# A change to a kernel

A Trainium2 kernel in raw Bass. Each change is traced through the code before it is run; then its result is given, and at the end why.

## The inputs

From the reference program:

~~~python
D_MODEL = 1024
BATCH = 1
SEQ = 512
DEPTH = 2
DA_HEADS = 4
DA_QK_DIM = 64
DA_V_DIM = 2 * DA_QK_DIM
DA_ROT_DIM = DA_QK_DIM // 4
ROPE_THETA = 500000.0
Q_BLOCK = 128
RET_HEADS = 4
RET_QK_DIM = 32
RET_V_DIM = 2 * RET_QK_DIM
RET_THETA = 10000.0
RET_CHUNK = 128
POOL_GROUPS = 4
POOL_DIM = 64
POOL_WINDOWS = (2, 4, 8, 16)
DA_WIDTH = DA_HEADS * DA_V_DIM
RET_WIDTH = RET_HEADS * RET_V_DIM
POOL_WIDTH = POOL_GROUPS * POOL_DIM
MIX_WIDTH = DA_WIDTH + RET_WIDTH + POOL_WIDTH
SPLIT_SIZES = (DA_HEADS * 2 * DA_QK_DIM, DA_HEADS * 2 * DA_QK_DIM, DA_WIDTH,
               RET_HEADS * RET_QK_DIM, RET_HEADS * RET_QK_DIM, RET_WIDTH, RET_WIDTH,
               POOL_WIDTH)
IN_WIDTH = 2560
D_FF = 2816
CONV_WIDTH = 3
EPS = 1e-6
N_META = 16
GRID_W = 64
GLA_HEADS = 4
GLA_DK = 64
GLA_DV = 128
GLA_KEY = GLA_HEADS * GLA_DK
GLA_VAL = GLA_HEADS * GLA_DV
GLA_RANK = 16
GLA_TAU = 16.0
CHUNK = 64
ATT_HEADS = 8
ATT_KV_HEADS = 2
HEAD_DIM = 64
ATT_Q = ATT_HEADS * HEAD_DIM
def setup_inputs(seed=0):
    out = dict(first_inputs(seed))
    for name, value in second_inputs(seed + 1).items():
        if name != "x":
            out[name + "_2"] = value
    return out
def setup_inputs(seed=0):
    import zlib
    import numpy as np
    out = dict(_drawn_inputs(seed))
    spreads = {}
    factors = {'meta_tokens_2': 3.312,
     'norm_gains_2': 4.562,
     'gla_b2_2': 5.688,
     'gla_gn_2': 8.0,
     'q_norm_2': 8.0,
     'k_norm_2': 8.0,
     'b_merge_2': 8.0,
     'final_norm_2': 2.731}
    for name, (base, spread) in spreads.items():
        noise = np.random.default_rng([zlib.crc32(name.encode()), seed]).standard_normal(out[name].shape)
        drawn = base * np.exp(spread * noise) if base else spread * noise
        out[name] = __import__('jax').numpy.asarray(drawn.astype(out[name].dtype))
    for name, factor in factors.items():
        out[name] = (out[name] * factor).astype(out[name].dtype)
    return out
~~~

## The kernel

This version passes the check below. Parts that the changes do not touch are left out, as marked.

~~~python
import math
from contextlib import ExitStack, contextmanager
import numpy as np
import concourse.bass as bass
from concourse import mybir
F32 = mybir.dt.float32
F32R = mybir.dt.float32r
ALU = mybir.AluOpType
ACT = mybir.ActivationFunctionType
AX_X = mybir.AxisListType.X
P = 128
D = 1024
KT = D // P
SEQ = 512
META = 16
TALL = SEQ + META
HALF = TALL // 2
LAYERS = 2
# ... lines 19 to 21 left out
SW = KT * P
# ... lines 23 to 46 left out
HEADS2 = 8
STEPS2 = HEADS2 * 5
# ... lines 49 to 81 left out
            sums.append(("c22", n))
            if n < b:
                gates.append(("p1", n + 1))
            sums += [("ug1", n), ("c12", n)]
            gates.append(("g2", n))
        sums.append(("ug2", b))
    return {k: i + 1 for i, k in enumerate(sums)}, {k: i + 1 for i, k in enumerate(gates)}
SUM_AT, GATE_AT = pair_steps()
def half_order():
    order = [("q", h) for h in range(4)]
    for s in range(5 * HEADS2):
        if s % 5:
            order.append(("max", s))
        if s % 5 == 2 and s // 5 >= 4:
# ... lines 96 to 101 stand in the diff
    def up(self, k=1):
        self.n += k
        return self.now()
    def now(self):
        v = self.n
        for reg, per in self.loops:
            v = reg * per + v
        return v
SETTLED = []
def settle(eng):
    eng.sem_inc(SETTLED[0], 1)
@contextmanager
def loop(eng, trips, events):
    starts = [t.n for t, _ in events]
# ... lines 116 to 126 left out
def build(nc, weights, params1, params2, consts1, consts2, tables1, tables2, x_in, meta_in, fnorm, out, stop=None):
    with ExitStack() as ctx:
# ... lines 129 to 134 left out
        whi = [sb(f"w_hi{i}", [P, SW], F32R) for i in range(2)]
        wlo = [sb(f"w_lo{i}", [P, SW], F32R) for i in range(2)]
        xh = sb("x_hi", [P, KT, TALL], F32R)
        xl = sb("x_lo", [P, KT, TALL], F32R)
# ... lines 139 to 153 left out
            U = sb("up", [P, TALL], F32, c)
# ... lines 155 to 228 left out
        mh, ml = xh, xl
        E1, E2 = sq[:, 0, :], sq[:, 1, :]
        RI2 = (rY, ss)
# ... lines 232 to 235 left out
        def view(bank_pair, T, n=P):
            return bank_pair[0:n, 0, 0:T] if T == SEQ else bank_pair[0:n, :, 0:HALF]
        def like(ap, T):
            return ap if T == SEQ else ap.rearrange("p (h t) -> p h t", h=2)
# ... lines 240 to 251 left out
        def gain1(norm, m, after=0):
            k = 32 * (now_layer[0] + after) + 8 * norm + m
# ... lines 254 to 261 left out
        xh_ready, xl_ready = sem("xh_ready"), sem("xl_ready")
# ... lines 263 to 313 left out
        half_ready = sem("half_ready")
        t2_full, p2_ready, phi_ready, plo_ready, pv2_done = (sem("t2_full"), sem("p2_ready"), sem("phi_ready"),
                                                            sem("plo_ready"), sem("pv2_done"))
        ln2_ready, ri2_ready, on2_ready, mh2_ready, ml2_ready = (sem("ln2_ready"), sem("ri2_ready"), sem("on2_ready"),
                                                                sem("mh2_ready"), sem("ml2_ready"))
# ... lines 319 to 371 left out
        def halves_by(h):
            return max(HALF_AT["q", h], HALF_AT["max", 5 * h + 4])
        eps_c, one_c = eps_one[:, 0:1], eps_one[:, 1:2]
        now_layer = [0]
        def at(per_layer, k):
            return now_layer[0] * per_layer + k
        def run_layers(layer1, layer2):
            for layer in (layer1, layer2):
                for i in range(LAYERS):
                    now_layer[0] = i
# ... lines 382 to 384 left out
        def _(sp):
# ... lines 386 to 400 left out
            def strips(first, count, ahead=0):
                if count >= 2:
                    with sp.Fori(0, count // 2) as j:
                        for a in range(2):
                            p = (first + a) % 2
                            sp.wait_ge(lo_ready, first + 2 * j + (a + 1))
                            sp.dma_start(stage[p][:, :], weights[first + 2 * j + (2 + a + ahead)]).then_inc(staged[p], 16)
                if count % 2:
                    s = first + count - 1
                    sp.wait_ge(lo_ready, s + 1)
                    sp.dma_start(stage[s % 2][:, :], weights[s + 2 + ahead]).then_inc(staged[s % 2], 16)
            def ffn2_strips(q, first, w0):
                p0 = first % 2
# ... lines 414 to 422 left out
                for k in range(2):
                    sp.wait_ge(lo_ready, first + k + 1)
# ... lines 425 to 429 left out
                for k in range(2):
                    sp.wait_ge(lo_ready, first + k + 3)
# ... lines 432 to 465 left out
            for i in range(LAYERS):
                now_layer[0] = i
                first = i * LAYER1
                strips(first, 10)
                for h in range(4):
                    lse_rows(h, 0)
                    strips(first + 10 + 3 * h, 1)
                    lse_rows(h, 1)
                    if h < 3:
                        strips(first + 11 + 3 * h, 2)
                strips(first + 20, LAYER1 - 20)
            for i in range(LAYERS):
                now_layer[0] = i
                first, w0 = LAYERS * LAYER1 + i * ORD2, LAYERS * LAYER1 + i * LAYER2
                ffn2_strips(2 * i, first, w0)
                first, w0 = first + 4, w0 + FFN2
# ... lines 482 to 484 left out
                strips(first, IN2, w0 - first)
                strips(first + IN2, MERGE2 + KT, w0 - first)
                ffn2_strips(2 * i + 1, first + IN2 + MERGE2 + KT, w0 + IN2 + MERGE2 + KT)
# ... lines 488 to 492 left out
        def _(act):
# ... lines 494 to 503 left out
            def split_hi():
# ... lines 505 to 508 left out
                nc.scalar.copy(whi[p][:, :], stage[p][:, :]).then_inc(hi_ready, 1)
            def wait_evacuated(k=1):
                act.wait_ge(evacuated, ev.up(k))
            def inverse_rms(dst, src, sem_, tally):
                chain(nc.scalar.activation(dst, src, ACT.Ln, bias=eps_c[0:dst.shape[0], :]))
# ... lines 514 to 517 left out
            def x_square(m, T):
                if m >= 2:
                    act.wait_ge(stats_full, stats.now() + m - 1)
                nc.scalar.activation(sq[:, m % 2, 0:T], xs(m, T), ACT.Square).then_inc(xsq_ready, 1)
            def x_scale(T):
                act.wait_ge(stats_full, stats.up(KT))
                inverse_rms(like(rB[:, 0:T], T), M[:, 1, :] if T == SEQ else view(M[:, 0:2, :], T), r_ready, yr)
            def norm_in(norm, updated):
                for m in range(KT):
# ... lines 527 to 530 left out
                    nc.scalar.activation(xh[:, m, 0:SEQ], xs(m, SEQ), ACT.Copy, scale=gain1(norm, m)).then_inc(xh_ready, 1)
# ... lines 532 to 536 left out
            def y_square(c):
                act.wait_ge(strip_done, free.now() + 1)
                if c >= 2:
                    act.wait_ge(ss_added, yss.now() + c - 1)
# ... lines 541 to 546 left out
            def fold(c, g=None):
                n = folds[0]
                if g is not None:
                    nc.scalar.activation(xh[:, c, :], x[:, c, :], ACT.Copy, scale=g).then_inc(xh_ready, 1)
# ... lines 551 to 555 left out
            def token_scale():
                act.wait_ge(stats_full, stats.up())
                inverse_rms(like(rB[:, 0:TALL], TALL), view(M[:, 0:2, :], TALL), r_ready, yr)
            def hi_of(dst, src, scale=1.0):
                nc.scalar.activation(dst, src, ACT.Copy, scale=scale).then_inc(mh_ready, 1)
            def mixer1():
# ... lines 562 to 572 left out
                def ret_inverse(m):
                    act.wait_ge(rvar_full, at(2, m + 1))
                    nc.scalar.activation(VR[:, 2 * m:2 * m + 2, :].rearrange("p a b -> p (a b)"), M[:, 3, :], ACT.Ln,
# ... lines 576 to 602 left out
                def log_sum(h, m):
                    act.wait_ge(s1_exp, at(32, 8 * h + 4 * m + 4))
                    c = slice(4 * m, 4 * m + 4)
                    nc.scalar.activation(SM1[:, h % 2, c], SM1[:, h % 2, c], ACT.Ln).then_inc(ls1_ready, 1)
# ... lines 607 to 615 left out
                def out_inverse(h):
                    act.wait_ge(o1_var, at(4, h + 1))
                    nc.scalar.activation(sq[:, h % 2, 0:SEQ], M[:, 3, :], ACT.Ln, bias=eps_c).then_inc(o1_ln, 1)
# ... lines 619 to 623 left out
                act.wait_ge(param_in, prm.up((48, 32)[now_layer[0]]))
# ... lines 625 to 710 left out
                act.wait_ge(evacuated, ev.now())
                for h in range(2):
                    act.wait_ge(o1_norm, at(4, h + 1))
                    hi_of(xh[:, h, 0:SEQ], PV[:, h, :])
                act.wait_ge(pool_full, at(2, 1))
                hi_of(xh[:, 6, 0:SEQ], s1_bank(0), gain(C_PSC, 0))
                two(probs, 3, 6)
                act.wait_ge(pool_full, at(2, 2))
                hi_of(xh[:, 7, 0:SEQ], s1_bank(1), gain(C_PSC, 1))
                act.wait_ge(o1_norm, at(4, 3))
                hi_of(xh[:, 2, 0:SEQ], PV[:, 2, :])
# ... lines 722 to 725 left out
                for m in range(2):
                    act.wait_ge(gated_ready, at(2, m + 1))
                    hi_of(xh[:, 4 + m, 0:SEQ], PR[:, 2 + m, :], 0.5)
                out_inverse(3)
                act.wait_ge(o1_norm, at(4, 4))
                hi_of(xh[:, 3, 0:SEQ], PV[:, 3, :])
            def conv_up(m, half, ahead=False):
# ... lines 733 to 736 left out
                if half == 1:
                    act.wait_ge(ff_ready, ffr.now())
# ... lines 739 to 754 left out
            def layer1():
                norm_in(0, now_layer[0] > 0)
# ... lines 757 to 774 left out
                if now_layer[0] == LAYERS - 1:
# ... lines 776 to 785 left out
            def ffn2(q, gains=None):
                first, base, nxt = free.now() - 3, NB2 * q, [0]
                p0 = first % 2
                def hi_block():
# ... lines 790 to 794 left out
                    if i < 4:
                        act.wait_ge(strip_done, first + (3, 6)[i // 2])
# ... lines 797 to 799 left out
                    nc.scalar.copy(half_of(whi, i, p0)[:, 0:block_width(i)], src).then_inc(blk_hi, 1)
                def x_hi(i):
                    act.wait_ge(xn_made, KT * q + i + 1)
                    nc.scalar.copy(xh[:, ORDER8[i], :], XN[:, ORDER8[i], :]).then_inc(xh_ready, 1)
                def t_hi(a):
                    act.wait_ge(pool_sum, t_count(q, a + 1))
                    nc.scalar.copy(TH[:, a, :, :], TS[:, a, :, :]).then_inc(xh_ready, 1)
                def f_hi(n):
                    nc.scalar.copy(F2[n % SLOTS_F][0][:, :], US[:, :]).then_inc(fh_ready, 1)
                def plain_gate(n):
                    act.wait_ge(strip_done, first + 2 * n + 3)
                    nc.scalar.activation(like(GS[:, :], TALL), view(M[:, 2:4, :] if n else acc[0], TALL), ACT.Silu).then_inc(evacuated, 1)
# ... lines 812 to 896 left out
            def mixer2(T=TALL):
# ... lines 898 to 902 left out
                def gate_log(t):
                    n = TILES2[t][1]
                    nc.scalar.activation(LG[0:n, t, :], LG[0:n, t, :], ACT.Ln, bias=one_c[0:n, :]).then_inc(lnz_ready, 1)
# ... lines 906 to 925 left out
                def inverse(i):
# ... lines 927 to 929 left out
                    nc.scalar.activation(like(QR[i % 2], T), view(acc[1], T), ACT.Ln, bias=eps_c).then_inc(q_ln, 1)
# ... lines 931 to 936 left out
                def g_inverse(h):
                    r = QD[:, h, :]
                    act.wait_ge(g_ms, at(4, h + 1))
                    nc.scalar.activation(like(r, T), view(acc[1], T), ACT.Ln, bias=eps_c).then_inc(g_ln, 1)
# ... lines 941 to 974 left out
                act.wait_ge(evacuated, ev.now() + 10)
# ... lines 976 to 978 left out
                act.wait_ge(evacuated, ev.now() + 11)
# ... lines 980 to 983 left out
                act.wait_ge(evacuated, ev.now() + 12)
# ... lines 985 to 988 left out
                act.wait_ge(evacuated, ev.now() + 13)
# ... lines 990 to 993 left out
                act.wait_ge(evacuated, ev.now() + 14)
# ... lines 995 to 1034 left out
                split_hi()
                ev.up(IN2)
            def attention2(T=TALL):
                def g_hi(h):
                    nc.scalar.activation(mh[:, h, :], QKO[:, h, :], ACT.Copy, scale=0.5).then_inc(gh_ready, 1)
                def probs(n):
                    t = n % 5
                    nk = TILES2[t][1]
                    act.wait_ge(t2_full, at(STEPS2, n + 1))
                    if n >= 3:
                        act.wait_ge(plo_ready, at(STEPS2, n - 2))
                    nc.scalar.activation(like(PF[0:nk, n % 3, :], T), view(acc[1], T, nk), ACT.Exp,
                                         scale=0.125).then_inc(p2_ready, 1)
                    act.wait_ge(p2_ready, at(STEPS2, n + 1))
# ... lines 1049 to 1061 stand in the diff
                    act.wait_ge(on2_ready, at(HEADS2, 2 * j + 2))
                    nc.scalar.copy(mh[:, 4 + j, :], sq[:, j % 2, :]).then_inc(mh2_ready, 1)
                act.wait_ge(g_out, at(4, 4))
# ... lines 1065 to 1071 stand in the diff
                        g_hi(2)
# ... lines 1073 to 1082 stand in the diff
                for c in range(KT):
                    for g in range(2):
                        nc.scalar.activation(GT[:, 2 * c + g, :], GT[:, 2 * c + g, :], ACT.Tanh, scale=0.5,
                                             bias=gain(G_BM + 8 * g, c)).then_inc(gate_act, 1)
                    if c == 0:
                        act.wait_ge(ml2_ready, at(4, 4))
                    split_hi()
                    wait_evacuated()
                    act.wait_ge(prod_ready, prod.up())
                    nc.scalar.activation(yh[:, c, :], T0[:, :], ACT.Copy, scale=0.5).then_inc(fh_ready, 1)
            def layer2():
                i = now_layer[0]
                third_hi()
                if i:
# ... lines 1097 to 1122 left out
        def _(dve):
            hi, free, data, lo_n, ev = Tally(), Tally(), Tally(2), Tally(), Tally(2)
            xhr, xlr, rr, ysc, steps = Tally(), Tally(), Tally(1), Tally(), Tally()
# ... lines 1126 to 1134 left out
            def split_lo():
# ... lines 1136 to 1139 left out
                nc.vector.tensor_tensor(wlo[p][:, :], stage[p][:, :], whi[p][:, :].bitcast(F32),
# ... lines 1141 to 1145 left out
            def evacuate(dst, T):
                a = wait_accumulated()
                link(nc.vector.tensor_tensor(like(dst, T), view(a, T), like(rB[:, 0:T], T), ALU.mult), evacuated, ev)
            def wait_r():
                dve.wait_ge(r_ready, rr.up())
            def scaled(Y, post):
                nc.vector.scalar_tensor_tensor(Y, Y, post, rY[:, 0:SEQ], ALU.mult, ALU.mult).then_inc(y_scaled, 1)
            def added(Y, m):
                dve.wait_ge(y_scaled, ysc.up())
                nc.vector.tensor_tensor(xs(m, SEQ), xs(m, SEQ), Y, ALU.add).then_inc(x_ready, 1)
            def x_rest(m, pre):
                dve.wait_ge(xh_ready, xhr.up())
                xlr.up()
                nc.vector.scalar_tensor_tensor(xl[:, m, 0:SEQ], xs(m, SEQ), pre, xh[:, m, 0:SEQ].bitcast(F32),
# ... lines 1160 to 1172 stand in the diff
                    dst = (PR[:, 0, :], PR[:, 1, :])[j] if j < 2 else PQ[:, (j - 2) % 4, :]
                    dve.wait_ge(rot_full, at(10, j + 1))
                    if j:
                        dve.wait_ge(roped, at(10, j))
                    nc.vector.tensor_tensor(RS[:, :], M[:, 3, :], tb1[:, (tab + 1) * SEQ:(tab + 2) * SEQ],
                                            ALU.mult).then_inc(sin_ready, 1)
                    dve.wait_ge(sin_ready, at(10, j + 1))
                    dve.wait_ge(cos_ready, at(10, j + 1))
                    if j:
                        nc.vector.tensor_tensor(dst, RC[:, j % 2, :], RS[:, :], ALU.add).then_inc(roped, 1)
                    else:
                        dve.wait_ge(causal_ready, at(2, 2))
                        for h in range(4):
                            r = slice(32 * h, 32 * h + 32)
# ... lines 1187 to 1276 left out
                def part_lo(k, dst, src, part, scale=None):
                    dve.wait_ge(mh_ready, at(8, k + 1))
                    if scale is None:
# ... lines 1280 to 1288 left out
                dve.wait_ge(param_in, prm.up((48, 32)[now_layer[0]]))
# ... lines 1290 to 1427 left out
                part_lo(0, xl[:, 0, 0:SEQ], PV[:, 0, :], xh[:, 0, 0:SEQ].bitcast(F32))
                two(probs_lo, 3, 6)
                part_lo(1, xl[:, 1, 0:SEQ], PV[:, 1, :], xh[:, 1, 0:SEQ].bitcast(F32))
                head_out(3)
                for m in range(2):
                    part_lo(2 + m, xl[:, 6 + m, 0:SEQ], s1_bank(m), xh[:, 6 + m, 0:SEQ].bitcast(F32), gain(C_PSC, m))
                part_lo(4, xl[:, 2, 0:SEQ], PV[:, 2, :], xh[:, 2, 0:SEQ].bitcast(F32))
                ret_gate(0)
                ret_gate(1)
                for m in range(2):
                    part_lo(5 + m, xl[:, 4 + m, 0:SEQ], PR[:, 2 + m, :], xh[:, 4 + m, 0:SEQ].bitcast(F32), 0.5)
                head_norm(3)
                part_lo(7, xl[:, 3, 0:SEQ], PV[:, 3, :], xh[:, 3, 0:SEQ].bitcast(F32))
            def store_y(Y, c, strips):
                a = wait_accumulated(strips)
                dve.wait_ge(sq_ready, ysq.up())
                link(nc.vector.tensor_copy(Y[:, c, :], a[:, 0, :]), evacuated, ev)
                split_lo()
                if 1 <= c < KT - 1:
                    if c > 1:
                        dve.wait_ge(ss_added, yss.now())
# ... lines 1449 to 1475 left out
            def layer1():
                if now_layer[0] == 0:
                    for m in range(KT):
                        x_rest(m, gain1(0, m))
# ... lines 1480 to 1497 left out
                last = now_layer[0] == LAYERS - 1
                seam(Yf, [gain1(3, m) for m in range(KT)], None if last else [gain1(0, m, 1) for m in range(KT)])
            folds = [0]
            def fold_add(c, g=None):
                n = folds[0]
                if g is not None:
                    dve.wait_ge(xh_ready, xhr.up())
                    nc.vector.scalar_tensor_tensor(xl[:, c, :], x[:, c, :], g, xh[:, c, :].bitcast(F32),
                                                   ALU.mult, ALU.subtract).then_inc(xl_ready, 1)
                    xlr.up()
# ... lines 1508 to 1516 left out
            def ffn2(q, g, gains=None):
                first, base, nxt = free.now() - 2, NB2 * q, [0]
                p0, f0, xh0 = first % 2, fhr.up(FT) - FT, xhr.up(KT + 4) - KT - 4
                def lo_block():
# ... lines 1521 to 1526 left out
                    nc.vector.tensor_tensor(half_of(wlo, i, p0)[:, 0:w], block_source(q, i, p0)[0],
                                            half_of(whi, i, p0)[:, 0:w].bitcast(F32), ALU.subtract).then_inc(blk_lo, 1)
                def x_norm(t):
                    nc.vector.scalar_tensor_tensor(XN[:, t, :], x[:, t, :], g(t), rB[:, :], ALU.mult, ALU.mult).then_inc(xn_made, 1)
                def x_lo(t):
                    i = ORDER8.index(t)
                    dve.wait_ge(xh_ready, xh0 + i + 1)
                    nc.vector.tensor_tensor(xl[:, t, :], XN[:, t, :], xh[:, t, :].bitcast(F32), ALU.subtract).then_inc(xl_ready, 1)
                    xlr.up()
                def t_lo(a):
                    dve.wait_ge(xh_ready, xh0 + KT + a + 1)
                    nc.vector.tensor_tensor(TL[:, a, :, :], TS[:, a, :, :], TH[:, a, :, :].bitcast(F32),
                                            ALU.subtract).then_inc(xl_ready, 1)
                    xlr.up()
# ... lines 1541 to 1551 left out
                def plain_up(n):
# ... lines 1553 to 1555 left out
                    if n:
                        dve.wait_ge(ff_ready, ffr.now())
                    link(nc.vector.tensor_tensor(like(US[:, :], TALL), view(acc[1], TALL), like(GS[:, :], TALL), ALU.mult), evacuated, ev)
# ... lines 1559 to 1564 left out
                def c22(n):
                    dve.wait_ge(blk_done, base + PLACE2["S1", n] + 1)
                    dve.wait_ge(ff_ready, ffr.now())
# ... lines 1568 to 1582 left out
                def update(d):
                    dve.wait_ge(blk_done, base + PLACE2["Db", d] + 1)
                    slot[0] += 1
                    s, xm = acc[(slot[0] - 1) % 2], like(x[:, d % KT, :], TALL)
# ... lines 1587 to 1646 left out
            def strip_out(dst, n=P, bank=0):
                dve.wait_ge(strip_done, data.up())
                link(nc.vector.tensor_tensor(like(dst, TALL), view(acc[bank], TALL, n), like(rB[0:n, :], TALL), ALU.mult),
                     evacuated, ev)
            def maxima(s):
                t, b = s % 5, s // 5 % 2
                nq = TILES2[t][1]
                dve.wait_ge(s2_full, at(STEPS2, s + 1))
                nc.vector.tensor_reduce(MX2[0:nq, b, t:t + 1], view(s2_slot(s), TALL, nq), mybir.AxisListType.XY,
                                        ALU.max).then_inc(s2_max, 1)
            def max_block(s):
# ... lines 1658 to 1662 left out
                dve.wait_ge(s2_max, at(STEPS2, s + 1))
                if h >= 4:
                    dve.wait_ge(t2_full, at(STEPS2, 5 * (h - 3)))
                nc.vector.tensor_tensor(NM[out, h % 4, c0:c0 + n], con[r, K_ID + r.start:K_ID + r.start + n],
                                        MX2[r, h % 2, t:t + 1].to_broadcast([n, n]), ALU.mult).then_inc(mxd_ready, 1)
            def mixer2(T=TALL):
# ... lines 1669 to 1674 left out
                def decayed(dm):
                    d, mt = dm // 2, dm % 2
                    dve.wait_ge(e_ready, at(4, dm + 1))
                    first, rest = (0, META) if d else (META - 1, META + 63)
                    for h in range(2):
# ... lines 1680 to 1682 left out
                        nc.vector.tensor_copy(DC[w, 2 * mt + h, 0:1], E1[r, first:first + 1])
# ... lines 1684 to 1752 left out
                def rope(i):
# ... lines 1754 to 1756 left out
                    nc.vector.tensor_tensor(like(QSIN, T), view(acc[1], T), like(sin, T), ALU.mult).then_inc(q_sin, 1)
# ... lines 1758 to 1919 left out
            def attention2(T=TALL):
# ... lines 1921 to 1925 left out
                def probs_lo(n):
                    nk = TILES2[n % 5][1]
                    dve.wait_ge(phi_ready, at(STEPS2, n + 1))
                    if n < 3:
                        dve.wait_ge(gl_ready, at(4, n + 1))
                    if n >= 3:
                        dve.wait_ge(pv2_done, at(STEPS2, n - 2))
                    nc.vector.tensor_tensor(PL[0:nk, n % 3, :], PF[0:nk, n % 3, :], PH[0:nk, n % 3, :].bitcast(F32),
                                            ALU.subtract).then_inc(plo_ready, 1)
                def out(h):
                    dve.wait_ge(ri2_ready, at(HEADS2, h + 1))
                    if h >= 4:
                        dve.wait_ge(ml2_ready, at(4, h // 2 - 1))
                    r = slice(64 * (h % 2), 64 * (h % 2) + 64)
                    o = M[0:64, 2 * (h % 2):2 * (h % 2) + 2, 0:HALF]
# ... lines 1941 to 1947 stand in the diff
                        max_block(n + AHEAD - 1)
                    if 2 <= n < 5:
                        g_lo(n - 1)
                    if n == STEPS2 - AHEAD + 2:
                        split_lo()
                    if n == STEPS2 - AHEAD + 4:
                        link(nc.vector.tensor_scalar(par[:, G_BM:G_BM + 16], par[:, G_BM:G_BM + 16], 0.5, None, ALU.mult),
# ... lines 1955 to 1962 stand in the diff
                    s = wait_accumulated()
                    G0, G1, pb = GT[:, 2 * c, :], GT[:, 2 * c + 1, :], M[:, 2 * (c % 2):2 * (c % 2) + 2, :]
                    dve.wait_ge(gate_act, ga.up(2))
                    chain(nc.vector.scalar_tensor_tensor(like(G1, TALL), like(G1, TALL), 1.0, view(pb, TALL), ALU.add, ALU.mult))
                    link(nc.vector.scalar_tensor_tensor(like(G0, TALL), like(G0, TALL), 1.0, view(s, TALL), ALU.add, ALU.mult),
                         evacuated, ev)
                    if c < KT - 1:
                        split_lo()
                    link(nc.vector.tensor_tensor(T0[:, :], G0, G1, ALU.add), prod_ready, prod)
                    dve.wait_ge(fh_ready, fhr.up())
                    link(nc.vector.scalar_tensor_tensor(yl[:, c, :], T0[:, :], 0.5, yh[:, c, :].bitcast(F32),
                                                        ALU.mult, ALU.subtract), ff_ready, ffr)
                    if c == KT - 1:
                        split_lo()
            def layer2():
                i = now_layer[0]
# ... lines 1979 to 1986 left out
                for c in range(KT):
                    s = wait_accumulated()
                    xm = like(x[:, c, :], TALL)
# ... lines 1990 to 2003 left out
        def _(pool):
# ... lines 2005 to 2028 left out
            def mixer1():
                def cos(j):
                    tab = 2 if j < 2 else 0
                    src = PR[:, j, :] if j < 2 else PQ[:, (j - 2) % 4, :]
                    pool.wait_ge(evacuated, ev.now() + (1, 2, 5, 6, 8, 9, 11, 12, 14, 15)[j])
# ... lines 2034 to 2052 left out
                pool.wait_ge(param_in, prm.up((48, 32)[now_layer[0]]))
# ... lines 2054 to 2065 left out
                pool.wait_ge(evacuated, ev.now() + 17)
                windows(0)
                pool.wait_ge(evacuated, ev.now() + 18)
# ... lines 2069 to 2072 left out
            def layer1():
                if now_layer[0] == 0:
                    load(par[:, 0:NP1], params1[0])
                    load(con[:, 0:NC1], consts1)
                    pool.wait_ge(xh_ready, KT)
# ... lines 2078 to 2086 left out
                if now_layer[0] < LAYERS - 1:
                    load(par[:, 0:NP1], params1[now_layer[0] + 1])
                pool.wait_ge(evacuated, ev.up(2 * FT + KT))
                if now_layer[0] < LAYERS - 1:
# ... lines 2091 to 2113 left out
            def attention2():
                def q_beside_maxima(h):
                    r, _ = head_rows(h)
                    pool.wait_ge(qs_ready, at(4, h // 2 + 1))
                    if h >= 4:
                        pool.wait_ge(t2_full, at(STEPS2, 5 * (h - 3)))
                    pool.wait_ge(half_ready, at(5 * HEADS2, HALF_AT["q", h] - 1))
                    nc.gpsimd.tensor_copy(NM[r, h % 4, :], QS[r, h, :].bitcast(F32)).then_inc(half_ready, 1)
                def max_half(s):
# ... lines 2123 to 2125 left out
                    _, r = head_rows(h)
                    c0 = TILES2[t][0] + r.start
                    pool.wait_ge(s2_max, at(STEPS2, s + 1))
                    if h >= 4:
                        pool.wait_ge(t2_full, at(STEPS2, 5 * (h - 3)))
                    pool.wait_ge(half_ready, at(5 * HEADS2, HALF_AT["max", s] - 1))
                    nc.gpsimd.tensor_scalar(NM[r, h % 4, c0:c0 + 64], con[r, K_ID + r.start:K_ID + r.stop],
                                            MX2[r, h % 2, t:t + 1], None, ALU.mult).then_inc(half_ready, 1)
                def out_lo(j):
                    pool.wait_ge(mh2_ready, at(4, j + 1))
                    nc.gpsimd.tensor_tensor(ml[:, 4 + j, :], sq[:, j % 2, :], mh[:, 4 + j, :].bitcast(F32),
                                            ALU.subtract).then_inc(ml2_ready, 1)
                    pool.wait_ge(ml2_ready, at(4, j + 1))
                for h in range(4):
# ... lines 2140 to 2152 stand in the diff
                    b11, b12 = XN[:, 0:4, 0:HALF], XN[:, 0:4, HALF:TALL]
                    b21, b22 = XN[:, 4:KT, 0:HALF], XN[:, 4:KT, HALF:TALL]
                    t1, t2, t3, t4 = (TS[:, a, :, :] for a in range(4))
                    nc.gpsimd.tensor_tensor(t1, b12, b11, ALU.subtract).then_inc(pool_sum, 1)
                    pool.wait_ge(pool_sum, t_count(q, 1))
                    nc.gpsimd.tensor_tensor(t2, b22, t1, ALU.subtract).then_inc(pool_sum, 1)
                    nc.gpsimd.tensor_tensor(t3, b22, b12, ALU.subtract).then_inc(pool_sum, 1)
                    pool.wait_ge(pool_sum, t_count(q, 2))
                    nc.gpsimd.tensor_tensor(t4, b21, t2, ALU.subtract).then_inc(pool_sum, 1)
                def s_sums(n):
                    g, u = STRIP2["g", n], STRIP2["u", n]
                    gate, up = ring2(g, p0), ring2(u, p0)
                    a11, a12 = gate[:, 0:4 * P], gate[:, 4 * P:SW]
                    a21, a22 = up[:, 0:4 * P], up[:, 4 * P:SW]
# ... lines 2167 to 2186 left out
                pool.wait_ge(xl_ready, 2 * KT * LAYERS + (3 * KT + 8) * (q // 2) + (2 * KT + 4) * (q % 2) + KT)
# ... lines 2188 to 2190 left out
            def layer2():
                i = now_layer[0]
# ... lines 2193 to 2203 left out
        def _(pe):
            hi, lo, ev, xlr, ffr, prm, pes = Tally(), Tally(), Tally(), Tally(), Tally(), Tally(), Tally()
# ... lines 2206 to 2210 left out
            def multiply(parts, start=True, stop=True, per_tile=None, split=None):
                sh, sl = split or (whi[strip[0] % 2], wlo[strip[0] % 2])
# ... lines 2213 to 2215 left out
                for tiles, ps, T in parts:
                    last = len(tiles) - 1
                    for n, (k, fh_, fl_, kt) in enumerate(tiles):
# ... lines 2219 to 2222 left out
                        for q, (ww, act_) in enumerate(((w, fh_), (w, fl_), (v, fh_))):
                            for b, t0, tn in hs:
                                ins = mm(ps[:, b, 0:tn], ww, act_[:, kt, t0:t0 + tn],
                                         start=start and n == 0 and q == 0, stop=stop and n == last and q == 2)
                ins.then_inc(strip_done, 1)
            def next_slot():
                pe.wait_ge(evacuated, ev.up())
                slot[0] += 1
                return acc[(slot[0] - 1) % 2]
            def project(T, h=None, l=None):
                h, l = h or xh, l or xl
                multiply([([(k, h, l, k) for k in range(KT)], next_slot(), T)])
            norms = [0]
            def x_stat(m, T):
                pe.wait_ge(xsq_ready, KT * norms[0] + m + 1)
# ... lines 2238 to 2265 stand in the diff
                for _ in range(n):
                    mm(M[:, 3, 0:2 * P], ones, con[:, 0:2 * P], start=True, stop=True)
            def y_stats(spare):
                pe.wait_ge(ss_added, yss.up(KT - 2))
                mm(M[:, 0, 0:SEQ], ones, ss[:, 0:SEQ], start=True, stop=False)
                pe.wait_ge(sq_ready, ysq.up(KT))
                mm(M[:, 0, 0:SEQ], ones, sq[:, 1, 0:SEQ], start=False, stop=True).then_inc(stats_full, 1)
                busy(spare)
            def down():
                for c in range(KT):
                    s = next_slot()
                    for j in range(3):
                        n = min(KT, FT - KT * j)
                        part_ready = (lambda: pe.wait_ge(ff_ready, ffr.up())) if c == 0 else None
# ... lines 2280 to 2284 left out
            def first_half():
# ... lines 2286 to 2289 left out
                half_strip(p, ps, range(4), "first")
                return ps
            def half_strip(p, ps, tiles, order):
                for k in tiles:
                    w, v = whi[p][:, k * P:(k + 1) * P], wlo[p][:, k * P:(k + 1) * P]
                    for q, (ww, part) in enumerate(((w, xh), (w, xl), (v, xh))):
                        ins = mm(ps[:, 0, 0:SEQ], ww, part[:, k, 0:SEQ], start=k == tiles[0] and q == 0 and order == "first",
                                 stop=k == tiles[-1] and q == 2 and order == "last")
                return ins
            def second_half(ps):
                p = strip[0] % 2
                strip[0] += 1
                half_strip(p, ps, range(4, KT), "last").then_inc(strip_done, 1)
            def mixer1():
# ... lines 2304 to 2431 left out
                ev_of = [ev.now() + 2]
                lead_pair()
# ... lines 2434 to 2437 left out
                pe.wait_ge(param_in, prm.up((48, 32)[now_layer[0]]))
# ... lines 2439 to 2549 left out
            def out_pair():
                slots, lag = [], 2
                for k in range(2):
                    pe.wait_ge(hi_ready, hi.up())
                    pe.wait_ge(lo_ready, lo.up())
                    slots.append(next_slot())
                def tile(k, n):
                    order = "first" if n == 0 else "last" if n == KT - 1 else "middle"
                    ins = half_strip((strip[0] + k) % 2, slots[k], [order1()[n]], order)
                    if n == KT - 1:
                        ins.then_inc(strip_done, 1)
                for n in range(KT):
                    pe.wait_ge(ml_ready, at(8, n + 1))
                    tile(0, n)
                    if n >= lag:
                        tile(1, n - lag)
                    if n == 3:
                        pe.wait_ge(o1_sq, at(4, 4))
                        pe.wait_ge(o1_ln, at(4, 3))
                        mm(M[:, 3, :], ones128, sq[:, 1, 0:SEQ], start=True, stop=True).then_inc(o1_var, 1)
                for n in range(KT - lag, KT):
                    tile(1, n)
                strip[0] += 2
            def layer1():
                mixer1()
# ... lines 2575 to 2587 stand in the diff
                busy(lead)
                folds[0] += 1
                pe.wait_ge(ss_added, folded_ss(n, KT - 2))
                for b, t0, tn in halves(TALL):
                    mm(M[:, b, 0:tn], ones, ss[:, t0:t0 + tn], start=True, stop=False)
                pe.wait_ge(sq_ready, folded_sq(n, KT - 1))
                for b, t0, tn in halves(TALL):
                    ins = mm(M[:, b, 0:tn], ones, sq[:, 1, t0:t0 + tn], start=False, stop=True)
                ins.then_inc(stats_full, 1)
                busy(spare)
            def ffn2(q):
                base, p0, f0, xl0 = NB2 * q, strip[0] % 2, ffr.up(FT) - FT, xlr.now()
                def first_two():
                    for _ in range(2):
                        pe.wait_ge(hi_ready, hi.up())
                        pe.wait_ge(lo_ready, lo.up())
                    slots = [next_slot(), next_slot()]
                    for t in ORDER8:
                        pe.wait_ge(xl_ready, xlr.up())
                        for k in range(2):
                            p = (p0 + k) % 2
                            w, v = whi[p][:, t * P:(t + 1) * P], wlo[p][:, t * P:(t + 1) * P]
                            for x, (ww, part) in enumerate(((w, xh), (w, xl), (v, xh))):
                                for b, t0, tn in halves(TALL):
                                    ins = mm(slots[k][:, b, 0:tn], ww, part[:, t, t0:t0 + tn],
# ... lines 2613 to 2616 left out
                def operand(name, k):
                    if name in ("A11", "A12", "S4"):
                        t, c = (k, 0) if name == "A11" else (4 + k, 0) if name == "A12" else (4 + k, HALF)
                        return xh[:, t, c:c + HALF], xl[:, t, c:c + HALF]
                    a = {"S1": 0, "S2": 1, "S3": 2, "A22": 3}[name]
                    return TH[:, a, k, :], TL[:, a, k, :]
                def product(name, n, bank, start):
                    i = PLACE2[name, n]
                    pe.wait_ge(blk_lo, base + i + 1)
                    if n == PLAIN2 and name in ("S1", "S2", "S3", "A22"):
                        pe.wait_ge(xl_ready, xl0 + KT + ("S1", "S2", "S3", "A22").index(name) + 1)
                    wh, wl = half_of(whi, i, p0), half_of(wlo, i, p0)
# ... lines 2629 to 2639 left out
                def down_half(half, d, s):
# ... lines 2641 to 2643 left out
                    wh, wl = half_of(whi, i, p0), half_of(wlo, i, p0)
# ... lines 2645 to 2657 left out
                multiply([([(k, xh, xl, k) for k in range(KT)], M[:, 2:4, :], TALL)], split=(W3H, W3L))
                project(TALL)
                pe.wait_ge(evacuated, ev.now() + 1)
                xlr.up(4)
                for j, (first, last, _, _) in enumerate(CHUNKS2):
                    p1(first)
                    for n in range(first, last + 1):
# ... lines 2665 to 2675 left out
                        if n < last:
# ... lines 2677 to 2694 left out
            def scores(s):
# ... lines 2696 to 2699 left out
                if s:
                    pe.wait_ge(s2_max, at(STEPS2, s))
# ... lines 2702 to 2706 left out
            def mixer2():
                T = TALL
                chunks = [(0, META)] + [(META + 64 * i, 64) for i in range(8)]
                def strip_of(per_tile=None, bank=0, before=1):
                    pe.wait_ge(evacuated, ev.up() + before)
                    multiply([([(k, xh, xl, k) for k in range(KT)], acc[bank], T)], per_tile=per_tile)
                def gate_logits():
                    pe.wait_ge(evacuated, ev.now() + 1)
# ... lines 2715 to 2733 left out
                def values_turned(t):
                    c0, n = TILES2[t]
                    pe.wait_ge(evacuated, ev.now() + 1)
# ... lines 2737 to 2826 left out
                strip_of(lambda: pe.wait_ge(xl_ready, xlr.up()), before=0)
# ... lines 2828 to 2922 left out
            def merge_tiles(k, bank, tiles):
                p = (strip[0] + k) % 2
                for t in tiles:
                    w, v = whi[p][:, t * P:(t + 1) * P], wlo[p][:, t * P:(t + 1) * P]
# ... lines 2927 to 2931 left out
            def merge_first_half(k):
                pe.wait_ge(hi_ready, hi.up())
                pe.wait_ge(lo_ready, lo.up())
                if k == 0:
                    pe.wait_ge(gl_ready, at(4, 4))
                    pe.wait_ge(s2_max, at(STEPS2, STEPS2))
                merge_slots.append(next_slot())
                merge_tiles(k, merge_slots[-1], range(4))
            def merge_second_halves():
                pe.wait_ge(ml2_ready, at(4, 3))
                pe.wait_ge(on2_ready, at(HEADS2, HEADS2 - 1))
# ... lines 2943 to 2947 left out
            def attention2():
                assert slot[0] % 2 == 0
                def scores_t(n):
                    h, t = n // 5, n % 5
                    c0, nk = TILES2[t]
                    if n:
                        pe.wait_ge(p2_ready, at(STEPS2, n))
# ... lines 2955 to 2957 left out
                    if t == 0:
                        pe.wait_ge(ones2_ready, at(9, 2 * (h // 4 * 2 + h % 2) + 3))
                        pe.wait_ge(mxd_ready, at(STEPS2, 5 * (h + 1)))
                        pe.wait_ge(half_ready, at(5 * HEADS2, halves_by(h)))
# ... lines 2962 to 2965 left out
                def values(n):
# ... lines 2967 to 2969 left out
                    if t == 0 and h >= 2:
                        pe.wait_ge(on2_ready, at(HEADS2, h - 1))
                    pe.wait_ge(plo_ready, at(STEPS2, n + 1))
# ... lines 2973 to 2979 left out
                pe.wait_ge(evacuated, ev.now() + 1)
                scores_t(0)
                pe.wait_ge(evacuated, ev.now() + 2)
                scores(AHEAD)
                for n in range(1, STEPS2 + 2):
                    if n + AHEAD < STEPS2:
                        scores(n + AHEAD)
                    if n < STEPS2:
                        scores_t(n)
                    if n == STEPS2:
# ... lines 2990 to 2994 left out
            def layer2():
                i = now_layer[0]
# ... lines 2997 to 3016 left out
def shape_constants():
# ... lines 3018 to 3043 left out
    for at, a in ((K_ID, ident), (K_ONES, ones), (K_ONE128, ones128), (K_BLK, blk), (K_PDA, pda), (K_PR, prt),
                  (K_CAUS, caus), (K_CAUS + P, caus.T), (K_REC, rec), (K_REC + 32, (1.0 / w).astype(f))):
# ... lines 3046 to 3053 left out
    for m in range(P):
        i, first = m % 16, m % 32 < 16
        pq[m + 16 if first else m - 16, m] = 1
        ang = (a_row, a_col)[m % 64 // 32][:, i]
        cq[m, META:] = np.cos(ang)
        sq_[m, META:] = np.sin(ang) * (-1 if first else 1)
# ... lines 3060 to 3063 left out
    for at, a in ((K_ID, ident), (K_ONES, ones), (K_ONE128, ones128), (K_BLK, blk), (K2_PQ, pq),
                  (K2_CF, fwd / 16), (K2_CB, bwd / 16)):
# ... lines 3066 to 3068 left out
def lay_out(a):
    strips = np.zeros((STRIPS + 2, P, KT, P), np.float32)
    n = 0
    def put(w, c, rows=None, at=0, width=P, cols=None):
        w = w[rows] if rows is not None else w
        k = w.shape[0] // P
        c0 = P * c if cols is None else cols
# ... lines 3076 to 3134 left out
    for at, name in ((C_PRE, "norm_mix_pre"), (C_POST, "norm_mix_post"), (C_SUB, "diff_subln"), (C_RETG, "ret_norm"),
                     (C_PSC, "pool_scale"), (C_MPRE, "norm_mlp_pre"), (C_MPOST, "norm_mlp_post"), (C_CB, "conv_b")):
# ... lines 3137 to 3159 left out
def kernel(**inputs):
    import concourse.bacc as _bacc
    from concourse.bass_utils import run_bass_kernel_spmd as _run
    a = {k: np.asarray(v) for k, v in inputs.items()}
# ... lines 3164 to 3168 left out
    args = {k: nc.dram_tensor(k, v.shape, F32, kind="ExternalInput").ap() for k, v in arrays.items()}
    out = nc.dram_tensor("out", (P, KT, SEQ), F32, kind="ExternalOutput").ap()
# ... lines 3171 to 3174 left out
~~~

## The check

Each version is built for the chip and then run in the instruction-level simulator with its race detector on. The run must end, and the outputs must be finite and agree with the reference within bounds. A version can fail by a data race, a semaphore race, a deadlock, NaN or inf, wrong values, a read of memory that it has not written, or a refusal by the build. The simulator fills memory that was never written with NaN and refuses most reads of bytes that still belong to an earlier tile. The race detector takes semaphore waits and drains, with what follows from them, as order. Queue order serves between TensorE's matmuls and transposes, except in the row-tile case below; on another engine it does not order a compute instruction's write after an earlier compute instruction's read, whatever the distance. It also counts as data races, when nothing orders them, two engines on one PSUM bank and 32-partition quadrant, reads included; two matmuls from different row tiles of one tiling mode into one bank and quadrant; and two Pool instructions in which different Q7 cores both read or both write the same 16 partitions, the cores being counted from each operand's start partition. A wait on an engine's compute instruction covers its earlier compute instructions. Most reads of SBUF or PSUM bytes last written under another tensor's name are refused, padding included.

## Change 1, to the kernel above

~~~diff
--- before.py
+++ after.py
@@ -96,6 +96,8 @@
             order.append(("q", s // 5))
     return {k: i + 1 for i, k in enumerate(order)}
 HALF_AT = half_order()
+def halves_until(s):
+    return max(v for (kind, k), v in HALF_AT.items() if (k if kind == "max" or k < 4 else 5 * k + 2) <= s)
 class Tally:
     def __init__(self, start=0):
         self.n, self.loops = start, []
@@ -1049,13 +1051,14 @@
                     if n >= 3:
                         act.wait_ge(pv2_done, at(STEPS2, n - 2))
                     nc.scalar.copy(PH[0:nk, n % 3, :], PF[0:nk, n % 3, :]).then_inc(phi_ready, 1)
-                def inverse_sums(h):
+                def log_sums(h):
                     act.wait_ge(pv2_done, at(STEPS2, 5 * (h + 1)))
                     if h >= 2:
                         act.wait_ge(on2_ready, at(HEADS2, h - 1))
                     o = M[64:P, 2 * (h % 2):2 * (h % 2) + 2, 0:HALF]
+                    nc.scalar.activation(like(RI2[h % 2][0:64, :], T), o, ACT.Ln).then_inc(ln2_ready, 1)
+                def inverse_sums(h):
                     r = RI2[h % 2][0:64, :]
-                    nc.scalar.activation(like(r, T), o, ACT.Ln).then_inc(ln2_ready, 1)
                     act.wait_ge(ln2_ready, at(HEADS2, h + 1))
                     nc.scalar.activation(r, r, ACT.Exp, scale=-1.0).then_inc(ri2_ready, 1)
                 def out_hi(j):
@@ -1065,7 +1068,7 @@
                 act.wait_ge(strip_done, free.now() + 1)
                 g_hi(0)
                 g_hi(1)
-                for n in range(STEPS2 + 5):
+                for n in range(STEPS2 + 6):
                     if n < STEPS2:
                         probs(n)
                     if n == 0:
@@ -1073,10 +1076,12 @@
                         g_hi(3)
                     if n == 4:
                         split_hi()
-                    if n >= 7 and (n - 7) % 5 == 0 and (n - 7) // 5 < HEADS2:
-                        inverse_sums((n - 7) // 5)
-                    if n >= 13 and (n - 13) % 10 == 0:
-                        out_hi((n - 13) // 10)
+                    if n >= 7 and n % 5 == 2:
+                        log_sums((n - 7) // 5)
+                    if n >= 8 and n % 5 == 3:
+                        inverse_sums((n - 8) // 5)
+                    if n >= 15 and n % 10 == 5:
+                        out_hi((n - 15) // 10)
             def merge():
                 ffr.up(KT)
                 act.wait_ge(half_bias, hb.up())
@@ -1160,13 +1165,12 @@
                                                ALU.mult, ALU.subtract).then_inc(xl_ready, 1)
             def seam(Y, post, pre):
                 wait_r()
-                for k in range(KT + 2):
+                for k in range(KT + 1):
                     if k < KT:
                         scaled(Y[:, k, :], post[k])
-                    if 1 <= k <= KT:
-                        added(Y[:, k - 1, :], k - 1)
-                    if k >= 2 and pre:
-                        x_rest(k - 2, pre[k - 2])
+                        added(Y[:, k, :], k)
+                    if k >= 1 and pre:
+                        x_rest(k - 1, pre[k - 1])
             def mixer1():
                 def rope(j):
                     tab = 2 if j < 2 else 0
@@ -1941,7 +1945,7 @@
                     nc.vector.tensor_tensor(like(sq[r, h // 2 % 2, :], T), o, like(RI2[h % 2][0:64, :], T),
                                             ALU.mult).then_inc(on2_ready, 1)
                 g_lo(0)
-                for n in range(STEPS2 + 4):
+                for n in range(STEPS2 + 5):
                     if n + AHEAD < STEPS2:
                         maxima(n + AHEAD)
                     if n + AHEAD - 1 < STEPS2:
@@ -1955,8 +1959,8 @@
                              half_bias, hb)
                     if 0 <= n - 1 < STEPS2:
                         probs_lo(n - 1)
-                    if n >= 8 and (n - 8) % 5 == 0:
-                        out((n - 8) // 5)
+                    if n >= 9 and n % 5 == 4:
+                        out((n - 9) // 5)
             def merge():
                 dve.wait_ge(ml2_ready, at(4, 4))
                 for c in range(KT):
@@ -2140,13 +2144,14 @@
                     q_beside_maxima(h)
                 for n in range(1, 5):
                     max_half(n)
-                for n in range(STEPS2 + 5):
+                for n in range(STEPS2 + 7):
                     if n + 5 < STEPS2:
                         max_half(n + 5)
                     if n % 5 == 2 and 17 <= n <= 32:
                         q_beside_maxima(n // 5 + 1)
-                    if n >= 14 and (n - 14) % 10 == 0:
-                        out_lo((n - 14) // 10)
+                    if n >= 16 and n % 10 == 6:
+                        pool.wait_ge(half_ready, at(5 * HEADS2, halves_until(n + 5)))
+                        out_lo((n - 16) // 10)
             def ffn2(q):
                 p0 = (LAYERS * LAYER1 + q // 2 * ORD2 + (q % 2) * (ORD2 - 4)) % 2
                 def t_sums():
@@ -2238,28 +2243,39 @@
                 for b, t0, tn in [(1, 0, SEQ)] if T == SEQ else halves(T):
                     ins = mm(M[:, b, 0:tn], ones, sq[:, m % 2, t0:t0 + tn], start=m == 0, stop=m == KT - 1)
                 ins.then_inc(stats_full, 1)
-            def lead_pair(lag=3):
+            def lead_pair():
+                lag = 0 if norms[0] else 3
                 p = strip[0] % 2
                 for _ in range(2):
                     pe.wait_ge(hi_ready, hi.up())
                     pe.wait_ge(lo_ready, lo.up())
                 slots = [next_slot(), next_slot()]
-                def tile(k, m):
-                    ins = half_strip((p + k) % 2, slots[k], [m], "first" if m == 0 else "last" if m == KT - 1 else "middle")
+                def hi_passes(k, m):
+                    for w in (whi[(p + k) % 2], wlo[(p + k) % 2]):
+                        mm(slots[k][:, 0, 0:SEQ], w[:, m * P:(m + 1) * P], xh[:, m, 0:SEQ],
+                           start=m == 0 and w is whi[(p + k) % 2], stop=False)
+                def rest_pass(k, m):
+                    ins = mm(slots[k][:, 0, 0:SEQ], whi[(p + k) % 2][:, m * P:(m + 1) * P], xl[:, m, 0:SEQ],
+                             start=False, stop=m == KT - 1)
                     if m == KT - 1:
                         ins.then_inc(strip_done, 1)
                 for m in range(KT):
-                    pe.wait_ge(xl_ready, xlr.up())
-                    tile(0, m)
-                    if m >= lag:
-                        tile(1, m - lag)
+                    pe.wait_ge(xh_ready, xlr.up())
+                    for k in range(2):
+                        if m >= lag * k:
+                            hi_passes(k, m - lag * k)
                     if m == 1 and norms[0] == 0:
                         pe.wait_ge(param_in, 32)
                     if m:
                         x_stat(m - 1, SEQ)
+                    pe.wait_ge(xl_ready, xlr.now())
+                    for k in range(2):
+                        if m >= lag * k:
+                            rest_pass(k, m - lag * k)
                 x_stat(KT - 1, SEQ)
                 for m in range(KT - lag, KT):
-                    tile(1, m)
+                    hi_passes(1, m)
+                    rest_pass(1, m)
                 strip[0] += 2
                 norms[0] += 1
             def busy(n):
@@ -2575,13 +2591,13 @@
                 out_pair()
                 for c in range(2, OUT1):
                     project(SEQ)
-                y_stats(11)
+                y_stats(7)
                 lead_pair()
                 with loop(pe, FT - 1, [(hi, 2), (lo, 2), (ev, 2)]):
                     for _ in range(2):
                         project(SEQ)
                 down()
-                y_stats(11 if now_layer[0] == 0 else 8)
+                y_stats(7 if now_layer[0] == 0 else 6)
             folds = [0]
             def fold_stats(lead=0, spare=0):
                 n = folds[0]
~~~

### Trace

1. Hunks in diff order.
 - New `halves_until(s)` over `HALF_AT`.
 - ACT: `inverse_sums` is split into `log_sums` (Ln) and `inverse_sums` (Exp), both on `RI2[h % 2]`, M banks, `ln2_ready` and `ri2_ready`.
 - ACT loop: 46 trips, with inverse and `out_hi` at new trips.
 - `seam`: `added(k)` directly follows `scaled(k)`, and `x_rest` lags by one (Y, x, xl).
 - DVE attention: 45 trips, `out` one trip later.
 - Pool: 47 trips, `out_lo` two trips later, plus a wait on `half_ready`.
 - PE `lead_pair`: lag 0 or 3, passes reordered, waits on `xh_ready` and then `xl_ready`.
 - `busy` counts in `y_stats` are smaller.

2. Trip counts.
 - ACT runs n=0..45. `log_sums` at 7,12,...,42 gives h=0..7. `inverse_sums` at 8,...,43 gives h=0..7. `out_hi` at 15,25,35,45 gives j=0..3.
 - DVE runs n=0..44. `out` at 9,14,...,44 gives h=0..7.
 - Pool runs n=0..46. `out_lo` at 16,26,36,46 gives j=0..3.
 Nothing is dropped or doubled, so per-layer totals of 8, 8, 8, 4 and 4 stay in step with `at(HEADS2, ...)` and `at(4, ...)`.

3. Does the Exp still see the Ln? `log_sums` increments `ln2_ready`; `inverse_sums` opens with `act.wait_ge(ln2_ready, at(HEADS2, h + 1))`. Between them ACT runs `probs(n+1)`, which writes PF and PH, not rY or ss. The write of RI2 over data that `out(h-2)` reads is held by `on2_ready, at(HEADS2, h - 1)`, kept in `log_sums`. `pv2_done 5(h+1)` also moved there and guards the M read.

4. M banks: Ln reads partitions 64..127 and `out` reads 0..63, so the quadrants differ. PE reuses a bank pair in `values` only after `on2_ready h-1`, which follows `ri2_ready` and hence the Ln. No collision from the split.

5. Can the later `out` starve PE? Take h=4. `values(20)` needs `on2_ready` 3, that is `out(2)` at DVE trip 19. That trip first needs `probs_lo(18)`, with `phi_ready` 19 and `pv2_done` 17, that is `values(16)`. It also needs `ri2_ready` 3 from ACT trip 18, whose `probs(18)` needs `t2_full` 19. All of these precede `values(20)`. The exact lag of `values` stands in left-out lines, but each requirement listed here names an earlier index. No cycle.

6. Sq slots. `out(4)` and `out(5)` overwrite sq slot 0 after `ml2_ready` 1. `out(4)` is at DVE trip 29; `out_lo(0)` is at Pool 16, from `out_hi(0)` at ACT 15, from `out(1)` at DVE 14. `out(6)` at 39 needs `out_lo(1)` at Pool 26, from ACT 25 and DVE 24. The chain descends both times.

7. Does Pool, blocked in `out_lo`, hold back PE? PE `scores_t(20)` needs `max_half(24)`, Pool trip 19, behind `out_lo(0)` at 16. That needs ACT trip 15, hence `scores_t(15)`, hence `max_half(19)` at Pool 14, already issued. For j=1, ACT 25 needs `scores_t(25)` and `max_half(29)`, issued at Pool 24. For j=2, ACT 35 needs `max_half(39)`, issued at Pool 34. j=3 needs `values(39)` through Ln(7), which does not depend on it: `merge_second_halves` opens with `ml2_ready` 3 and `on2_ready` 7, met by `out_lo(2)` and `out(6)`. Its left-out later waits are not altered.

8. The new Pool wait. `HALF_AT` gives q0..q3 = 1..4, then each s with s%5≠0, with q4 after max 22.
 - n=16: `halves_until(21)` = 4 + 17 = 21, the value of max 21, issued on this very trip.
 - n=26: s=31 gives 4 + 25 + q4 + q5 = 31. q4 and q5 went out at n=17 and 22.
 - n=36 and 46: 4 + 32 + 4 = 40. q7 went out at n=32 and max 39 at n=34.
 So Pool never waits on its own later instruction, and the layer stride is `5 * HEADS2` = 40.

9. Is that wait enough for the Q7 cores? `max_half(21)` is of head 4 and uses the rows of the other half of an even head, by `_, r = head_rows(h)`; with start 64 its cores differ from those of the full-height `out_lo`. The Trainium skill's GPSIMD page says consecutive Pool instructions are no barrier between cores. The wait at 21 covers max 21, and the queue before it is chained by `half_ready` waits. After `out_lo` the line `pool.wait_ge(ml2_ready, at(4, j + 1))` precedes max 22. Closed on both sides.

10. MX2 overwritten by `maxima` of head h while Pool reads head h-2? `scores_t(5(h-2))` waits `halves_by(h-2)` before PE issues the scores of head h, about six trips ahead, and `maxima` waits `s2_full`. The `out_lo` shift does not touch this.

11. `seam`. k=0: scaled(0), added(0). k=1: scaled(1), added(1), x_rest(0). k=7: scaled, added, x_rest(6). k=8: x_rest(7). `added` waits `y_scaled` at k+1, so the in-place Y write is ordered. `x_rest` waits for `xh_ready`, and the ACT copy consumes the x that `added` announced. The same-engine read of x by `x_rest` is ordered through ACT. Eight of each still run.

12. `lead_pair` uses one tally for two semaphores. In layer1 each norm gives 8 `xh_ready` (`norm_in`) and 8 `xl_ready` (`x_rest`); the mixer's own parts use `mh_ready` and `ml_ready`. Pool's formula `2 * KT * LAYERS` confirms 16 xl per layer. First trip: wait xh 1, then xl 1. m=7: both 8. Counts agree, and layer2 sees the same `xlr`.

13. Coverage and accumulation. With lag 3, slot 1 gets tiles 0..4 in the loop and 5..7 in the tail; with lag 0 it gets 0..7 and the tail range is empty. Each tile has whi·xh, wlo·xh, whi·xl. `start` is true only for tile 0 with whi, `stop` only on the last rest pass. `strip_done` rises for slot 0, then slot 1. The two slots and M bank 1 are separate groups.

14. Did the xl wait protect more than xl? Slot writes are behind `evacuated` in `next_slot`, strips behind `hi_ready` and `lo_ready`. `x_stat(m-1)` writing M bank 1 waits `xsq_ready`, which follows `x_ready` from DVE in an updated norm, hence all earlier DVE reads of M.

15. Cycle among x_stat, square and xh? Square(m) needs x_stat(m-2), issued at PE trip m-1 after xh m only, before the wait on xl m. That asks less than before. DVE's `x_rest(m)` needs only xh m+1. No cycle even if ACT squares before copying.

16. `busy` merely repeats matmuls into M bank 3 with `start=True`; fewer repeats change no semaphore.

17. The forecast is a pass. The riskiest new access is the full-height `out_lo` right after an even head's `max_half`, closed by `pool.wait_ge(half_ready, at(5 * HEADS2, halves_until(n + 5)))`. What remains uncertain is in left-out lines of `norm_in` and `values`.

Verdict before the run: it passes the check (chance of passing: 88 in 100).

### Result

The version passed the check.

## Why change 1 passed

A near version failed with a data race:

~~~text
RaceCondition: Serialization hazard (Pool instruction with Q7 core 0 reading SBUF partitions 64-79 then Pool instruction with Q7 core 4 reading SBUF partitions 64-79): the earlier instruction is Pool instruction #344 and engine Pool is only synchronized with Pool instructions through #343 when the current instruction issues; two Q7 cores both reading, or both writing, the same 16 SBUF partitions at the same time can corrupt data and hang the Pool engine (seen on trn2 hardware). Make the Pool engine wait for the earlier instruction's completion before it issues the current one.
Earlier instruction:
[cut]
~~~

From that version to this one:

~~~diff
--- before.py
+++ after.py
@@ -97,4 +97,6 @@
     return {k: i + 1 for i, k in enumerate(order)}
 HALF_AT = half_order()
+def halves_until(s):
+    return max(v for (kind, k), v in HALF_AT.items() if (k if kind == "max" or k < 4 else 5 * k + 2) <= s)
 class Tally:
     def __init__(self, start=0):
@@ -2149,4 +2151,5 @@
                         q_beside_maxima(n // 5 + 1)
                     if n >= 16 and n % 10 == 6:
+                        pool.wait_ge(half_ready, at(5 * HEADS2, halves_until(n + 5)))
                         out_lo((n - 16) // 10)
             def ffn2(q):
~~~

The fragile place is Pool's `out_lo`, moved from trips 14, 24, 34, 44 to 16, 26, 36, 46. Trip 16 first issues `max_half(21)`, of head 4. For an even head it reads the upper rows, `con[r, ...]` and `MX2[r, ...]`, from partition 64, so Q7 core 0 reads partitions 64-79. `out_lo` then reads `sq[:, j % 2, :]` from partition 0, so core 4 reads those partitions. Its own `mh2_ready` wait does not cover that Pool instruction.

The near version lacks only `halves_until` and `pool.wait_ge(half_ready, at(5 * HEADS2, halves_until(n + 5)))`. Its message names exactly core 0 then core 4 on 64-79, with Pool synchronized only through #343 when #344 is the earlier one. The pair is likely `max_half(21)` and `out_lo(0)`, since the later text is cut. Trip 26, with `max_half(31)` of head 6, has the same shape.

In the earlier kernel `out_lo` followed `max_half(19)` and `max_half(29)`, of odd heads, whose rows start at 0, so both core maps agree.

The new wait asks for 21 at trip 16, 31 at 26, and 40 at 36 and 46. All are already issued, so it cannot block itself. The deciding rule comes from the message: two Q7 cores may not both read the same 16 partitions unsynchronized.

On a chip. No chip run of this version is shown, and a pass in the simulator leaves that open.

The trace in hindsight. The forecast was right. Step 9 decided it, with step 8 supplying the counts 21, 31 and 40, which recount correctly.

Step 5 is false in "`pv2_done` 17, that is `values(16)`": `probs_lo(18)` waits `at(STEPS2, n - 2)`, which is 16, that is `values(15)`. Its conclusion holds.

Step 10's "about six trips ahead" is a guess, as the value of `AHEAD` is not printed. Steps 11 and 14 rest on left-out lines of `norm_in`, and step 5 also on the unseen lag of `values`. The pass settles those doubts for the simulator's check.

To carry over. When a full-height Pool instruction is moved among half-height ones, find its new predecessor and that operand's start partition. If the Q7 core maps differ, check for a wait on the predecessor's completion, and that its count is already issued.
